# A change to a kernel

A Trainium2 kernel in raw Bass. Each change is traced through the code before it is run; then its result is given, and at the end why.

## The inputs

From the reference program:

~~~python
D_MODEL = 1024
BATCH = 1
SEQ = 512
DEPTH = 2
GRID_W = 64
CTX_LEN = 256
N_MIXERS = 4
Q_BLOCK = 128
ROPE_BASE = 10000.0
EPS = 1e-6
F32 = jnp.float32
MLA_HEADS = 16
MLA_Q_RANK = 384
MLA_KV_RANK = 256
MLA_NOPE = 64
MLA_ROPE = 32
MLA_V = 64
MLA_WIDTH = MLA_HEADS * MLA_V
GLA_HEADS = 4
GLA_DK = D_MODEL // 2
GLA_DV = D_MODEL
GLA_GATE_RANK = 16
GLA_GATE_NORM = 16.0
GLA_CHUNK = 64
GQA_HEADS = 16
GQA_KV_HEADS = 4
GQA_HEAD_DIM = 64
GQA_WIDTH = GQA_HEADS * GQA_HEAD_DIM
SSD_INNER = 2 * D_MODEL
SSD_HEAD_DIM = 64
SSD_HEADS = SSD_INNER // SSD_HEAD_DIM
SSD_GROUPS = 4
SSD_STATE = 128
SSD_CONV = 5
SSD_CHUNK = 64
SSD_XBC = SSD_INNER + 2 * SSD_GROUPS * SSD_STATE
N_EVEN = (DEPTH + 1) // 2
N_ODD = DEPTH // 2
SSM_WIDTH = D_MODEL // 4
SSM_GROUP = 16
SSM_GROUPS = SSM_WIDTH // SSM_GROUP
SSM_STATE = 64
GMLP_WIDTH = D_MODEL - SSM_WIDTH
GMLP_HEAD = 128
GMLP_HEADS = GMLP_WIDTH // GMLP_HEAD
CHUNK = 128
EVEN_IN = SSM_WIDTH + 2 * GMLP_WIDTH
CONV_WIDTH = 3
D_FF = 2816
def setup_inputs(seed=0):
    out = dict(first_inputs(seed))
    for name, value in second_inputs(seed + 1).items():
        if name != "x":
            out[name + "_2"] = value
    return out
def setup_inputs(seed=0):
    import zlib
    import numpy as np
    out = dict(_drawn_inputs(seed))
    spreads = {}
    factors = {'mla_q_norm': 8.0,
     'mla_kv_norm': 8.0,
     'gla_b_gf': 4.978,
     'gla_b_gb': 5.019,
     'gla_o_norm': 3.257,
     's5_b_glu_2': 31.568}
    for name, (base, spread) in spreads.items():
        noise = np.random.default_rng([zlib.crc32(name.encode()), seed]).standard_normal(out[name].shape)
        drawn = base * np.exp(spread * noise) if base else spread * noise
        out[name] = __import__('jax').numpy.asarray(drawn.astype(out[name].dtype))
    for name, factor in factors.items():
        out[name] = (out[name] * factor).astype(out[name].dtype)
    return out
~~~

## The kernel

This version passes the check below. Parts that the changes do not touch are left out, as marked.

~~~python
from contextlib import ExitStack
import numpy as np
import concourse.bass as bass
from concourse import mybir
D, T, TC = 1024, 512, 256
N = T + TC
P = 128
KD = D // P
TX, TCX, TN = T // P, TC // P, N // P
H, NOPE, ROPE, HV = 16, 64, 32, 64
QR, KVR = 384, 256
GH, GK, GV = 4, 128, 256
# ... lines 13 to 16 left out
GM = 6
DFF = 2816
FH = DFF // P // 2
# ... lines 20 to 23 left out
EAGER = ("up", "ch", "dn", "od")
BANKS2 = 4
VECS = [("cond", 16), ("ada_b0", 48), ("ada_b1", 48), ("norm_g0", 16), ("norm_g1", 16),
        ("final_g", 8), ("q_g", 3), ("kv_g", 2), ("b_gf", 4), ("b_gb", 4), ("o_g", 2),
        ("mix_g0", 8), ("mix_g1", 8), ("ffn_g0", 8), ("ffn_g1", 8), ("final_g2", 8),
        ("lam_re", 8), ("lam_im", 8), ("log_dt", 8), ("s5_d", 2), ("b_glu", 2), ("v_g", 6),
        ("od_w", 24), ("od_b", 8), ("ffn_w0", 132), ("ffn_w1", 132), ("ffn_b0", 44), ("ffn_b1", 44)]
VAT, _at = {}, 0
for _n, _w in VECS:
    VAT[_n] = (_at, _w)
    _at += _w
NV = _at
NORMS = [("n0", 8, D, N), ("cq", 3, QR, N), ("ckv", 2, KVR, N), ("n1", 8, D, N)]
NORMS += [(f"o{h}", 2, GV, T) for h in range(GH)]
NORMS += [(n, 8, D, T) for n in ("f1", "mix0", "ffn0", "mix1", "ffn1", "f2")]
NI = {n[0]: i for i, n in enumerate(NORMS)}
NK = [sum(n[1] for n in NORMS[:i]) for i in range(len(NORMS) + 1)]
NA = [sum(n[1] - 1 for n in NORMS[:i]) for i in range(len(NORMS) + 1)]
SPLITS = [("n0", 8), ("cq", 3), ("ckv", 2), ("attn", 8), ("n1", 8)]
SPLITS += [(f"o{h}", 2) for h in range(GH)]
SPLITS += [("mix0", 8), ("gm", 6), ("s5", 2)]
# ... lines 45 to 54 stand in the diff
NU = len(UNITS)
def unit_keys(q):
    return list(range(TN)) if q < TX else list(range(TX, TN))
LOG_EXP = "natural_log_exp_and_others"
GV_AT, GG_AT = [0, 1, 2], [3, 4]
BACK = 5
SX_AT = [[0, 1, 2], [3, 4, 5], [6, 7]]
EV_K = [2, 3, 4, 5, 6, 7, 0, 1]
def here(places, l):
    return [i for i, at in enumerate(places) if at == l]
class Plan:
    def __init__(self):
        self.index, self.free, self.first, self.count = {}, [], [], []
        self.split, self.units, self.ada = [], [], 0
        self.last = {}
        n = 0
        def tile(key, free, weights=(), again=None):
            self.index[key] = len(self.free)
            self.free.append(free)
            start = len(self.split)
            if again is not None:
                start, weights_n = self.first[self.index[again]], self.count[self.index[again]]
            else:
                weights_n = len(weights)
                for w in weights:
                    if len(self.split) % UT == 0:
                        self.units.append(("split", len(self.split) // UT))
                    self.split.append(w)
            self.first.append(start)
            self.count.append(weights_n)
            for i in range(start, start + weights_n):
                self.last[("split", i // UT)] = len(self.free) - 1
# ... lines 87 to 94 left out
        def ktiles(name, m, k=KD):
            return [(name, i, m) for i in range(k)]
        def norm(name):
            tile(("ss", name), [("n_rs", 2 * NI[name] + 1)])
# ... lines 99 to 120 left out
            tile(("S", u), [("p", u + 1)])
# ... lines 122 to 125 left out
        for u in range(NU):
# ... lines 127 to 130 left out
            if u % TN == 5:
                ada_t(*more[u // TN])
            if u + 2 < NU:
                score(u + 2)
            tile(("PT", u), [("pt", u + 1)])
            if u:
# ... lines 137 to 143 stand in the diff
        tile("r", [("gr", 1)], ktiles("gr", 0))
        def decay(h, d):
            tile((("gf", "gb")[d], h), [("g_min", 2 * h + d + 1), ("g_log", 6 * h + 3 * d + 1)])
        tile(("gq", 0), [("gq", 1)], ktiles("gin", 0))
        decay(0, 0)
        decay(0, 1)
        for h in range(GH):
            tile(("gk", h), [("gk", h + 1)], ktiles("gin", 4 + h))
            w = [("gin", k, 8 + 2 * h + m) for k in range(KD) for m in range(2)]
            for l in range(8):
                for t in here(GV_AT, l):
                    tile(("gv", h, t), [("gv", 3 * h + t + 1)], w, None if t == 0 else ("gv", h, 0))
                for m in here(GG_AT, l):
                    tile(("gg", h, m), [("gg", 2 * h + m + 1)], ktiles("gin", 16 + 2 * h + m))
                tile(("lev", h, l), [("lev", 8 * h + l + 1)])
            if h + 1 < GH:
                tile(("gq", h + 1), [("gq", h + 2)], ktiles("gin", h + 1))
# ... lines 161 to 168 left out
            norm(f"o{h}")
            if h + 1 < GH:
                decay(h + 1, 1)
        for m in range(8):
            tile(("l1", m), [("resid", RAT["l1"] + m + 1)], ktiles("wout1", m))
        norm("f1")
        norm("mix0")
        for m in range(2):
            tile(("su", m), [("su", m + 1)], ktiles("ein", m))
        for w in range(3):
            for j in SX_AT[w]:
                tile(("sx", j), [("sx", j + 1)])
            wt = [("ein", k, 8 + 2 * w + m) for k in range(KD) for m in range(2)]
            tile(("mv", w), [("mv", w + 1)], wt)
        for m in range(GM):
            tile(("mu", m), [("mu", m + 1)], ktiles("ein", 2 + m))
        for m in range(GM):
            tile(("mg", m), [("mg", m + 1)])
        for c in range(2):
            tile(("sy", c), [("sy", c + 1)])
        for c in range(2):
            tile(("glu", c), [("glu", c + 1)])
        for m in range(8):
# ... lines 192 to 210 stand in the diff
        norm("f2")
        self.nsplit = -(-len(self.split) // UT)
        self.unit_at = {u: i for i, u in enumerate(self.units)}
        self.load_after, most = [], -1
        for c in range(len(self.units)):
            if c >= RAW and self.units[c - RAW][0] == "raw":
# ... lines 217 to 219 left out
        for n, (s, c) in enumerate(zip(self.first, self.count, strict=True)):
            for i in range(s, s + c):
                self.first_use.setdefault(i // UT, n)
PLAN = Plan()
class Serial:
    def __init__(self, engine, sem, own):
        self.engine, self.sem, self.own, self.counts = engine, sem, own, {}
    def __call__(self, instruction, name=None):
        name = name or self.own
        self.counts[name] = self.counts.get(name, 0) + 1
# ... lines 230 to 236 stand in the diff
    plan = PLAN
    ctx = ExitStack()
    sems = {}
    def sem(name):
        if name not in sems:
            sems[name] = ctx.enter_context(nc.semaphore("s_" + name))
        return sems[name]
    def sb(name, shape, dt=fp32):
        return ctx.enter_context(nc.sbuf_tensor(name, [P] + shape, dt))
    def place(at, name, shape, dt=fp32):
        scope = ExitStack()
        if at:
            scope.enter_context(nc.sbuf_tensor(f"before_{name}", [P, at], fp32))
        t = scope.enter_context(nc.sbuf_tensor(name, [P] + shape, dt))
        scope.close()
        return t
    with ctx:
        PS = [ctx.enter_context(nc.psum_tensor(f"ps{i}", [P, 1024], fp32)) for i in range(BANKS2)]
        raw = sb("raw", [RAW, UT * P])
        whi, wlo = sb("whi", [CONV, UT * P], fp22), sb("wlo", [CONV, UT * P], fp22)
        X = sb("X", [KD, T])
        vec = sb("vec", [NV])
        ident, ones = sb("ident", [P]), sb("ones", [2 * P])
        hf = sb("hf", [2, N])
        sq = sb("sq", [3, N])
        acc, rstd = sb("acc", [N]), sb("rstd", [N])
        small2 = sb("small2", [2])
        eps1 = sb("eps1", [2])
# ... lines 265 to 267 left out
        CX = place(0, "CX", [KD, TC])
# ... lines 269 to 273 left out
        craw = place(28672, "craw", [5, N])
        Q, Pr, PT, K = (place(28672 + 1536 * i, n, [2, N]) for i, n in enumerate(["Q", "Pr", "PT", "K"]))
        small = place(34816, "small", [3, 8])
        Ahi, Alo = place(20992, "Ahi", [KD, N], fp22), place(27136, "Alo", [KD, N], fp22)
        gR, masks = place(33280, "gR", [N]), place(34048, "masks", [8, P])
        ghi, glo = place(2048, "ghi", [KD, T], fp22), place(6144, "glo", [KD, T], fp22)
        wg = place(10240, "wg", [2, 512])
        gv, S = place(11264, "gv", [TN, GV]), place(12800, "S", [2, 4, GV])
        ex = place(14848, "ex", [2, 2, T])
        gk, bF, nB = (place(16896 + N * i, n, [N]) for i, n in enumerate(["gk", "bF", "nB"]))
        kT = place(19200, "kT", [N])
        gG = place(19968, "gG", [2, T])
        gq, At, Am = (place(T * i, n, [T]) for i, n in enumerate(["gq", "At", "Am"]))
        edge = place(3 * T, "edge", [20])
        Fhi, Flo = place(0, "Fhi", [FH, T], fp22), place(5632, "Flo", [FH, T], fp22)
        cv = place(11264, "cv", [3, 2, T])
        tmp = place(33280, "tmp", [2, 2 * T])
        lB, lC = place(0, "lB", [2, 2, P]), place(512, "lC", [2, SG, 32])
        glw = place(1024, "glw", [2, SW])
        gmw, bs = place(1536, "gmw", [GM, P]), place(2304, "bs", [GM, P])
        U = place(3072, "U", [2, T])
        wS = place(4096, "wS", [TX, 2, SG, P])
        mst = place(12288, "mst", [TX])
# ... lines 297 to 303 stand in the diff
        decayed_kT = [kT[:, :], sq[:, 0, :]]
        wtmp = sq[:, :, :].rearrange("p a t -> p (a t)")[:, 0:2 * T]
        def v_(name, i=0, n=1):
            return vec[:, VAT[name][0] + i:VAT[name][0] + i + n]
        block = ctx.enter_context(nc.Block())
        split_at = []
        @block.sync
        def _(sy):
            ns = {}
            for c, (kind, i) in enumerate(plan.units):
                if c >= RAW:
                    was, j = plan.units[c - RAW]
                    if was == "split":
                        sy.wait_ge(sem("wlo"), j + 1)
                    else:
                        sy.wait_ge(sem("psum"), plan.last[(was, j)] + 1)
                sy.dma_start(raw[:, c % RAW, :], a["units"][c]).then_inc(sem(f"ld{c % RAW}"), 16)
            for k in range(KD):
                sy.wait_ge(sem("out"), k + 1)
                sy.dma_start(a["out"][:, k, :], X[:, k, :]).then_inc(sem("stored"), 16)
            sy.wait_ge(sem("stored"), 16 * KD)
        @block.tensor
        def _(pe):
            at = [0]
            def tile(key):
                n = plan.index[key]
                assert n == at[0], (key, n, at[0])
                at[0] += 1
                if n >= BANKS2:
                    for name, value in plan.free[n - BANKS2]:
                        pe.wait_ge(sem(name), value)
                return PS[n % BANKS2]
            def done(last):
                last.then_inc(sem("psum"), 1)
# ... lines 338 to 350 left out
            def linear(key, hi, lo, k_at, ready, cols, offset=0, ks=None, col0=0):
                ps = PS[plan.index[key] % BANKS2]
                ks = ks or list(range(plan.count[plan.index[key]]))
                for i, k in enumerate(ks):
                    if ready is not None:
                        pe.wait_ge(sem("lo"), ready + i)
                    w = tuple(weights(key, offset + i))
                    for c0, c1 in cols:
                        last = product(ps[:, col0 + c0:col0 + c1], w, (hi[:, k_at + k, c0:c1], lo[:, k_at + k, c0:c1]),
                                       i == 0, i == len(ks) - 1)
                return last
            def norm(name):
                _, k, _, n = NORMS[NI[name]]
                ps = tile(("ss", name))
                pe.wait_ge(sem("n_acc"), NA[NI[name] + 1])
                for c0 in range(0, n, T):
                    last = nc.tensor.matmul(ps[:, c0:min(n, c0 + T)], ones[:, 0:P], acc[:, c0:min(n, c0 + T)],
                                            start=True, stop=True)
                done(last)
# ... lines 370 to 385 left out
            BOTH, XO = [(0, T), (T, N)], [(0, T)]
# ... lines 387 to 408 left out
            pe.wait_ge(sem("lo"), SAT["ckv"] + 2)
# ... lines 410 to 424 left out
                ps = tile(("S", u))
# ... lines 426 to 467 left out
                ps = tile(("OT", m))
# ... lines 469 to 581 left out
            for m in range(GM):
                tile(("mu", m))
                done(linear(("mu", m), Ahi, Alo, 0, None, XO))
            for m in range(GM):
                ps = tile(("mg", m))
                pe.wait_ge(sem("mvn"), TX)
                pe.wait_ge(sem("gmw"), 1)
                for t in range(TX):
                    last = nc.tensor.matmul(ps[:, t * P:(t + 1) * P], mV[:, t, m * P:(m + 1) * P], gmw[:, m, :],
                                            start=True, stop=True)
                done(last)
            for c in range(2):
# ... lines 594 to 600 left out
                done(last)
            for c in range(2):
                ps = tile(("glu", c))
                pe.wait_ge(sem("y2"), 2)
                for k in range(2):
                    last = nc.tensor.matmul(ps[:, 0:T], glw[:, k, c * P:(c + 1) * P], U[:, k, :], start=k == 0, stop=k == 1)
# ... lines 607 to 633 stand in the diff
                tile(("od", m))
                done(linear(("od", m), Fhi, Flo, 0, SAT["od"] + 1, XO))
            ffn(1)
            norm("f2")
            assert at[0] == len(plan.free)
        @block.scalar
        def _(ac):
            for name in ("vec", "ident"):
                t = {"vec": vec, "ident": ident}[name]
                ac.dma_start(t[:, :], a[name]).then_inc(sem("consts"), 16)
            ac.dma_start(rope[:, :], a["rope"]).then_inc(sem("consts"), 16)
            ac.dma_start(eps1[:, :], a["eps1"]).then_inc(sem("consts"), 16)
            ac.dma_start(X[:, :, :], a["xT"]).then_inc(sem("xl"), 16)
            ac.dma_start(CX[:, :, :], a["ctxT"]).then_inc(sem("cl"), 16)
            nc.scalar.preload_act_table_set(LOG_EXP)
            do = Serial(ac, sem, "act")
            converted = [0]
            def convert(n):
                while converted[0] < plan.nsplit:
                    s = converted[0]
                    if s >= CONV and plan.last[("split", s - CONV)] > n:
                        break
                    c = plan.unit_at[("split", s)]
# ... lines 657 to 660 left out
                    ac.wait_ge(sem(f"ld{c % RAW}"), 16 * (c // RAW + 1))
                    if s >= CONV:
                        ac.wait_ge(sem("psum"), plan.last[("split", s - CONV)] + 1)
                    nc.scalar.activation(whi[:, s % CONV, :], raw[:, c % RAW, :], ACT.Copy).then_inc(sem("whi"), 1)
                    converted[0] += 1
                    split_at.append(n)
            def psum(key):
                n = plan.index[key]
                convert(n - 1)
                ac.wait_ge(sem("psum"), n + 1)
                if key[0] in EAGER:
                    convert(n)
                return PS[n % BANKS2]
            def act(out, in_, f, bias=None, scale=1.0, sem_name=None, accum=None):
                kw = {} if accum is None else {"accum_out": accum}
                if bias is not None:
                    kw["bias"] = bias
                do(nc.scalar.activation(out, in_, f, scale=scale, **kw), sem_name)
            def squares(name, tiles, waits):
                i = NI[name]
                for k in range(NORMS[i][1]):
                    g = NK[i] + k
                    if g >= 3:
                        g3 = g - 3
                        j = max(x for x in range(len(NORMS)) if NK[x] <= g3)
                        ac.wait_ge(sem("n_acc"), NA[j] + max(1, g3 - NK[j]))
                    for name_, value in waits(k):
                        ac.wait_ge(sem(name_), value)
                    for src, c0, c1 in tiles(k):
                        act(sq[:, g % 3, c0:c1], src, ACT.Square, sem_name="n_sq")
            def root(name):
                i = NI[name]
                _, _, width, n = NORMS[i]
                nc.scalar.preload_act_table_set(LOG_EXP)
                ps = psum(("ss", name))
                if i:
                    ac.wait_ge(sem("n_use"), i)
                act(rstd[:, 0:n], ps[:, 0:n], ACT.Ln, eps1[:, 0:1], 1.0 / width, "n_rs")
                act(rstd[:, 0:n], rstd[:, 0:n], ACT.Exp, None, -0.5, "n_rs")
            split = [0]
            def high(dst):
                ac.wait_ge(sem("hf"), split[0] + 1)
                act(dst, hf[:, split[0] % 2, 0:dst.shape[-1]], ACT.Copy, sem_name="hi")
                split[0] += 1
            ac.wait_ge(sem("consts"), 64)
            act(cnd[:, :], v_("cond", 0, 16), ACT.Silu, sem_name="cnd")
            nc.scalar.preload_act_table_set(LOG_EXP)
            ac.wait_ge(sem("xl"), 16)
            ac.wait_ge(sem("cl"), 16)
            both = lambda k: [(X[:, k, :], 0, T), (CX[:, k, :], T, N)]
            only = lambda k: [(X[:, k, :], 0, T)]
# ... lines 712 to 715 left out
            for m in range(5):
                ps = psum(("c", m))
                act(craw[:, m, :], ps[:, 0:N], ACT.Copy, sem_name="craw")
# ... lines 719 to 721 left out
            for m in range(8):
                ps = psum(("gate0", m))
                act(gate0[:, m, :], ps[:, 0:N], ACT.Silu, sem_name="gate0")
# ... lines 725 to 734 left out
            for t in range(TN):
                ps = psum(("v", t))
                act(V[:, t, :], ps[:, :], ACT.Copy, sem_name="v")
            nc.scalar.preload_act_table_set(LOG_EXP)
            sc = float(NOPE + ROPE) ** -0.5
            def qk(h):
                ps = psum(("Q", h))
                act(Q[0:64, h % 2, :], ps[0:64, 0:N], ACT.Copy, sem_name="q_nope")
                ps = psum(("K", h))
                act(K[0:64, h % 2, :], ps[0:64, 0:N], ACT.Copy, None, sc, "k_nope")
            def softmax(u):
                n = P * len(unit_keys(UNITS[u][1]))
                ps = psum(("S", u))
                if u >= 2:
                    ac.wait_ge(sem("psum"), plan.index[("PT", u - 2)] + 1)
                ac.wait_ge(sem("mx"), u + 1)
# ... lines 751 to 766 left out
            ac.dma_start(wg[0:32, :, :], a["wg"]).then_inc(sem("glc"), 16)
            ac.dma_start(masks[:, :, :], a["masks"]).then_inc(sem("glc"), 16)
# ... lines 769 to 772 left out
            act(gR[0:32, :], ps[0:32, 0:N], ACT.Copy, sem_name="gr")
# ... lines 774 to 776 left out
            def level(h, l):
                ac.wait_ge(sem("le"), 28 * h + 4 * l)
# ... lines 779 to 788 left out
            for h in range(GH):
                ps = psum(("gk", h))
                act(gk[:, :], ps[:, 0:N], ACT.Copy, sem_name="gk")
                for l in range(8):
                    for t in here(GV_AT, l):
                        ps = psum(("gv", h, t))
                        act(gv[:, 2 * t:2 * t + 2, :], ps[:, 0:T].rearrange("p (i v) -> p i v", i=2), ACT.Copy, sem_name="gv")
                    for m in here(GG_AT, l):
                        ps = psum(("gg", h, m))
                        act(gG[:, m, :], ps[:, 0:T], ACT.Copy, sem_name="gg")
                    if l < 7:
                        level(h, l + 1)
                ac.wait_ge(sem("edge"), 4 * h + 4)
                act(edge[:, 10:20], edge[:, 0:10], ACT.Exp, sem_name="kx")
# ... lines 803 to 809 left out
                act(kT[:, :], ps[:, 0:N], ACT.Copy, sem_name="kT")
# ... lines 811 to 813 left out
                act(decayed_kT[1], ps[:, 0:N], ACT.Copy, sem_name="kT")
                act(gG[:, :, :], gG[:, :, :], ACT.Silu, sem_name="gs")
                if h + 1 < GH:
                    ac.wait_ge(sem("qd"), 2 * h + 2)
                    queries(h + 1)
                for m in range(2):
                    ps = psum(("go", h, m))
                    act(ex[:, 1, m, :], ps[:, 0:T], ACT.Copy, sem_name="go")
# ... lines 822 to 830 left out
            for t, n in [(lB, "lB"), (lC, "lC"), (glw, "glw")]:
                ac.dma_start(t[tuple([slice(None)] * len(t.shape))], a[n]).then_inc(sem("s5c"), 16)
            ac.wait_ge(sem("sp_a"), 1)
            act(sp[:, 1, :], v_("log_dt", 0, 8), ACT.Exp, sem_name="sp_b")
            ac.wait_ge(sem("sp_a"), 2)
            act(sp[:, 3, :], sp[:, 2, :], ACT.Exp, sem_name="sp_b")
            ac.wait_ge(sem("sp_a"), 3)
            act(sp[:, 7, :], sp[:, 6, :], ACT.Sin, sem_name="sp_b")
            act(sp[:, 8, :], sp[:, 9, :], ACT.Sin, sem_name="sp_b")
# ... lines 840 to 843 left out
            for t, n in [(gmw, "gmw"), (bs, "bs")]:
                ac.dma_start(t[tuple([slice(None)] * len(t.shape))], a[n]).then_inc(sem("evc"), 16)
            root("f1")
            squares("mix0", only, lambda k: [("resid", RAT["f1"] + k + 1)])
            root("mix0")
            for k in range(KD):
                high(Ahi[:, k, 0:T])
            for m in range(2):
                ps = psum(("su", m))
                act(U[:, m, :], ps[:, 0:T], ACT.Copy, sem_name="su")
            for w in range(3):
# ... lines 855 to 857 left out
                act(mV[:, :, w * 256:(w + 1) * 256], ps[:, :].rearrange("p (t v) -> p t v", t=TX),
                    ACT.Gelu_apprx_tanh, sem_name="mv")
            nc.scalar.preload_act_table_set(LOG_EXP)
            for t in range(TX):
                act(hf[:, 0, 0:GM * P], mV[:, t, :], ACT.Square, None, 1.0, "mv_ss", mst[:, t:t + 1])
            act(mst[:, :], mst[:, :], ACT.Ln, eps1[:, 0:1], 1.0 / (GM * P), "mv_ss")
            act(mst[:, :], mst[:, :], ACT.Exp, None, -0.5, "mv_rs")
            for m in range(GM):
                ps = psum(("mu", m))
# ... lines 867 to 873 stand in the diff
                act(U[:, c, :], U[:, c, :], ACT.Gelu_apprx_tanh, sem_name="y2")
            for c in range(2):
# ... lines 876 to 896 stand in the diff
                                    v_(f"ffn_b{l}", c), v_(f"ffn_w{l}", 88 + c), "ca")
                        if 1 <= r <= FH:
                            j = (2 * l + f) * FH + r - 1
                            ac.wait_ge(sem("conv"), 4 * j + 4)
# ... lines 901 to 918 stand in the diff
                    ac.wait_ge(sem("ch"), m + 1)
# ... lines 920 to 928 stand in the diff
        def _(po):
            def add(h, l):
                po.wait_ge(sem("lev"), 8 * h + l + 1)
                nc.gpsimd.tensor_tensor(At[:, :], At[:, :], Am[:, :], ALU.add).then_inc(sem("ladd"), 1)
# ... lines 933 to 941 stand in the diff
                    if out is not im:
                        turned[0] += 1
                        last.then_inc(sem("turn"), 1)
                        po.wait_ge(sem("turn"), turned[0])
                last.then_inc(sem("shp"), 1)
            turned = [0]
            sums = [(plan.index[("lev", h, l)], h, l) for h in range(GH) for l in range(1, 8)]
            masked = back = False
            for s in range(plan.nsplit):
                if not back and split_at[s] > plan.index[("mg", 1)]:
# ... lines 952 to 954 left out
                while sums and sums[0][0] < split_at[s]:
                    add(*sums.pop(0)[1:])
                po.wait_ge(sem("whi"), s + 1)
                nc.gpsimd.tensor_tensor(wlo[:, s % CONV, :], raw[:, plan.unit_at[("split", s)] % RAW, :],
                                        whi[:, s % CONV, :].bitcast(fp32), ALU.subtract).then_inc(sem("wlo"), 1)
                if not masked and s * UT >= plan.first[plan.index[("mv", 0)]]:
                    masked = True
                    po.wait_ge(sem("evc"), 16 * 2)
                    nc.gpsimd.affine_select(out=gmw[:, :, :], in_=gmw[:, :, :], compare_op=ALU.is_ge, fill=0.0,
                                            base=0, pattern=[[0, GM], [1, P]], channel_multiplier=-1)\
                        .then_inc(sem("gmw"), 1)
        @block.vector
        def _(ve):
            do = Serial(ve, sem, "dve")
            TTi, TSi, STTi = nc.vector.tensor_tensor, nc.vector.tensor_scalar, nc.vector.scalar_tensor_tensor
            def tt(out, x, y, op, s=None):
                do(TTi(out, x, y, op), s)
            def ts(out, x, s1, s2, op0, op1=None, s=None):
                do(TSi(out, x, s1, s2, op0, op1) if op1 is not None else TSi(out, x, s1, None, op0), s)
            def stt(out, x, sc, y, op0, op1, s=None):
                do(STTi(out, x, sc, y, op0, op1), s)
            def psum(key):
                ve.wait_ge(sem("psum"), plan.index[key] + 1)
                return PS[plan.index[key] % BANKS2]
            ADD, SUB, MUL, MAX, MIN = ALU.add, ALU.subtract, ALU.mult, ALU.max, ALU.min
            nsq = [0]
            def sums(name):
                i = NI[name]
                _, k_, _, n = NORMS[i]
                per = 2 if name in ("n0", "n1") else 1
                if i:
                    ve.wait_ge(sem("psum"), plan.index[("ss", NORMS[i - 1][0])] + 1)
                for k in range(1, k_):
                    ve.wait_ge(sem("n_sq"), nsq[0] + per * (k + 1))
                    g = NK[i] + k
                    first = sq[:, (g - 1) % 3, 0:n] if k == 1 else acc[:, 0:n]
                    tt(acc[:, 0:n], first, sq[:, g % 3, 0:n], ADD, "n_acc")
                nsq[0] += per * k_
            made, waiting = [0], []
            def low():
                dst, i = waiting.pop(0)
                hi, lo = dst
                ve.wait_ge(sem("hi"), i + 1)
# ... lines 998 to 1002 left out
            def queued(hi, lo):
                waiting.append(((hi, lo), made[0]))
                made[0] += 1
# ... lines 1006 to 1008 left out
            def apply(name, src, gain, hi, lo, n, extra=None):
                i = NI[name]
                ve.wait_ge(sem("n_rs"), 2 * i + 2)
                for k in range(NORMS[i][1]):
                    b = to_split(n)
                    if extra is None:
                        stt(b, src(k), gain(k), rstd[:, 0:n], MUL, MUL, "hf")
                    else:
                        stt(b, src(k), gain(k), rstd[:, 0:n], MUL, MUL)
                        tt(b, b, extra(k), MUL, "hf")
                    queued(hi(k), lo(k))
                flush()
                ts(small2[:, 0:1], eps1[:, 0:1], 1.0, None, MUL, s="n_use")
            def modulated(name, layer, hi, lo):
                i = NI[name]
                ve.wait_ge(sem("n_rs"), 2 * i + 2)
                for k in range(KD):
                    b = to_split(N)
                    for c, (src, s) in enumerate([(X, slice(0, T)), (CX, slice(T, N))]):
                        tt(b[:, s], src[:, k, :], rstd[:, s], MUL)
                        ts(b[:, s], b[:, s], sc1[:, layer, 2 * k + c:2 * k + c + 1], mod[:, layer, 2 * k + c:2 * k + c + 1],
                           MUL, ADD, s="hf" if c else None)
# ... lines 1031 to 1043 left out
            ve.wait_ge(sem("consts"), 64)
# ... lines 1045 to 1052 left out
            ve.wait_ge(sem("craw"), 5)
            sums("cq")
            ps = psum("kr")
            r, r2 = slice(64, 96), slice(96, 128)
# ... lines 1057 to 1068 left out
            def q_rope(h):
                ps = psum(("Q", h))
                ve.wait_ge(sem("q_nope"), h + 1)
# ... lines 1072 to 1079 left out
            def out(u):
                h, q = UNITS[u]
                ve.wait_ge(sem("p"), u + 1)
# ... lines 1083 to 1105 left out
            for m in range(8):
                ps = psum(("OT", m))
                b = to_split(N)
                ve.wait_ge(sem("gate0"), m + 1)
# ... lines 1110 to 1112 left out
            def resid(key, m, gate=None, n_sem="resid"):
                ps = psum(key)
                if gate is None:
                    tt(X[:, m, :], ps[:, 0:T], X[:, m, :], ADD, n_sem)
                else:
                    stt(X[:, m, :], ps[:, 0:T], gate, X[:, m, :], MUL, ADD, n_sem)
# ... lines 1119 to 1124 left out
            def decay(h, d):
                ps = psum((("gf", "gb")[d], h))
                b = (bF, nB)[d]
                ve.wait_ge(sem("g_log"), 6 * h + 3 * d + 1)
                ts(b[:, :], ps[:, 0:N], v_(("b_gf", "b_gb")[d], h), 0.0, ADD, MIN, s="g_min")
                ve.wait_ge(sem("g_log"), 6 * h + 3 * d + 3)
# ... lines 1131 to 1142 left out
            for h in range(GH):
                ve.wait_ge(sem("kx"), 11 * h) if h else None
# ... lines 1145 to 1161 left out
                def masked(l):
# ... lines 1163 to 1166 left out
                    if l and h + l > 1:
                        ve.wait_ge(sem("ladd"), 7 * h + l - 1)
                    tt(dst, src, m, MUL, "lev")
                ve.wait_ge(sem("glc"), 32)
                exponents(1)
                masked(0)
                ve.wait_ge(sem("gk"), h + 1)
                for l in range(1, 8):
# ... lines 1175 to 1178 left out
                    ve.wait_ge(sem("lx"), 7 * h + l)
# ... lines 1180 to 1184 left out
                for d in range(2):
                    ve.wait_ge(sem("kx"), 11 * h + 6 + 5 * d)
                    e = ex[:, d, :, :].rearrange("p a t -> p (a t)")
                    tt(e[:, 0:N], e[:, 0:N], gk[:, :], MUL, "kd")
                for j in range(2):
                    ve.wait_ge(sem("qx"), 2 * h + j + 1)
# ... lines 1191 to 1207 left out
                ve.wait_ge(sem("gs"), h + 1)
# ... lines 1209 to 1214 left out
            ve.wait_ge(sem("s5c"), 16 * 3)
            lr, li = col(0), v_("lam_im", 0, 8)
            ts(lr, v_("lam_re", 0, 8), -1e-4, None, MIN, s="sp_a")
            ve.wait_ge(sem("sp_b"), 1)
# ... lines 1219 to 1233 left out
            ve.wait_ge(sem("sp_b"), 4)
# ... lines 1235 to 1282 left out
            ve.wait_ge(sem("n_rs"), 2 * NI["f1"] + 2)
# ... lines 1284 to 1306 left out
            for c in range(TX):
# ... lines 1308 to 1310 left out
                if c == 1:
                    ve.wait_ge(sem("mv_rs"), 1)
                    for t in range(TX):
                        ts(mV[:, t, :], mV[:, t, :], mst[:, t:t + 1], None, MUL, s="mvn")
                if c < TX - 1:
# ... lines 1316 to 1319 left out
                    tt(col(24), col(26), col(27), SUB)
                    tt(col(26), gi, ct, MUL)
                    tt(col(27), gr, st_, MUL)
                    tt(col(25), col(26), col(27), ADD)
                    for i in range(2):
                        first = wS[:, c + 1, i, :, 0]
                        tt(col(26), col(24 + i), col(3), MUL)
                        tt(first, first, col(26), ADD)
            for j in range(BACK):
                rotate(None, j, True)
            for m in range(GM):
                ps = psum(("mg", m))
                v4 = lambda y: y.rearrange("p (c t) -> p c t", c=4)
                stt(v4(tmp[:, 1, 0:T]), v4(ps[:, 0:T]), v_("v_g", m), bs[:, m:m + 1, :].to_broadcast([P, 4, P]), MUL, ADD, "mg")
# ... lines 1334 to 1340 stand in the diff
                stt(U[:, c, :], U[:, c, :], v_("s5_d", c), ps[:, 0:T], MUL, ADD, "sy")
            for c in range(2):
                ve.wait_ge(sem("glu"), c + 1)
# ... lines 1344 to 1362 stand in the diff
                                for back in (1, 2):
                                    y = cv[:, j % 3, part, back:T]
                                    stt(y, ps[:, part * T:part * T + T - back], v_(f"ffn_w{l}", 44 * (2 - back) + c), y,
                                        MUL, ADD, "conv")
                        if r_:
                            j = (2 * l + f) * FH + r_ - 1
                            ve.wait_ge(sem("se"), j + 1)
                            e = tmp[:, j % 2, 0:T]
                            b = to_split(T)
# ... lines 1372 to 1402 stand in the diff
                stt(X[:, k, :], X[:, k, :], v_("final_g2", k), rstd[:, 0:T], MUL, MUL, "out")
def _swap(w):
    return np.concatenate([w[..., 8:16], w[..., 0:8], w[..., 24:32], w[..., 16:24]], -1)
def _matrices(w):
    z = lambda *s: np.zeros(s, np.float32)
# ... lines 1408 to 1421 left out
    m["oin"], m["oout"] = w["od_w_in_2"][0], w["od_w_out_2"][0]
    for l in range(2):
        m[f"up{l}"], m[f"dn{l}"] = w["ffn_w_up_2"][l], w["ffn_w_down_2"][l]
# ... lines 1425 to 1427 left out
def _arrays(w):
# ... lines 1429 to 1480 left out
    eps1 = np.zeros((P, 2), np.float32)
# ... lines 1482 to 1502 left out
~~~

## The check

Each version is built for the chip and then run in the instruction-level simulator with its race detector on. The run must end, and the outputs must be finite and agree with the reference within bounds. A version can fail by a data race, a semaphore race, a deadlock, NaN or inf, wrong values, a read of memory that it has not written, or a refusal by the build. The simulator fills memory that was never written with NaN and refuses most reads of bytes that still belong to an earlier tile. The race detector takes semaphore waits and drains, with what follows from them, as order. Queue order serves between TensorE's matmuls and transposes, except in the row-tile case below; on another engine it does not order a compute instruction's write after an earlier compute instruction's read, whatever the distance. It also counts as data races, when nothing orders them, two engines on one PSUM bank and 32-partition quadrant, reads included; two matmuls from different row tiles of one tiling mode into one bank and quadrant; and two Pool instructions in which different Q7 cores both read or both write the same 16 partitions, the cores being counted from each operand's start partition. A wait on an engine's compute instruction covers its earlier compute instructions. Most reads of SBUF or PSUM bytes last written under another tensor's name are refused, padding included.

## Change 1, to the kernel above

~~~diff
--- before.py
+++ after.py
@@ -45,10 +45,13 @@
 for _l in range(2):
     SPLITS += ([("mix1", 8), ("od", 8)] if _l else [])
     SPLITS += [(f"ffn{_l}", 8), (f"act{_l}0", FH), (f"act{_l}1", FH)]
-SAT, _at = {}, 0
+LATE = ["ffn0", "mix1", "ffn1"]
+SAT, HAT, _at, _hat = {}, {}, 0, 0
 for _n, _w in SPLITS:
-    SAT[_n] = _at
+    SAT[_n], HAT[_n] = _at, _hat
     _at += _w
+    _hat += 0 if _n in LATE else _w
+LAT = {n: 8 * i for i, n in enumerate(LATE)}
 RESID = ["l0", "l1", "f1", "ev", "f00", "f01", "od", "f10", "f11"]
 RAT = {n: 8 * i for i, n in enumerate(RESID)}
 UNITS = [(h, q) for h in range(H) for q in range(TN)]
@@ -137,7 +140,7 @@
                 tile(("O", u - 1), [("o", u)])
         tile(("O", NU - 1), [("o", NU)])
         for m in range(8):
-            tile(("OT", m), [("hf", SAT["attn"] + m + 1)])
+            tile(("OT", m), [("hf", HAT["attn"] + m + 1)])
         for m in range(8):
             tile(("l0", m), [("residc", m + 1)], ktiles("wout0", m))
         norm("n1")
@@ -192,19 +195,21 @@
             tile(("ev", m), [("resid", RAT["ev"] + m + 1)],
                  [("eout", k, m) for k in EV_K])
         def ffn(l):
-            norm(f"ffn{l}")
             for f in range(2):
                 for j in range(FH):
                     tile(("up", l, f, j), [("conv", 4 * ((2 * l + f) * FH + j + 1))],
                          ktiles(f"up{l}", f * FH + j) + ktiles(f"up{l}", 2 * FH + f * FH + j))
+                    if f == j == 0:
+                        norm(f"ffn{l}")
                 for m in range(8):
                     tile(("dn", l, f, m), [("resid", RAT[f"f{l}{f}"] + m + 1)],
                          [(f"dn{l}", f * FH + k, m) for k in range(FH)])
         ffn(0)
-        norm("mix1")
         for m in range(8):
             tile(("ch", m), [("ch", m + 1)], ktiles("oin", 8 + m) + ktiles("oin", 16 + m))
-            tile(("bg", m), [("hf", SAT["od"] + m + 1)], ktiles("oin", m))
+            if m == 0:
+                norm("mix1")
+            tile(("bg", m), [("hf", HAT["od"] + m + 1)], ktiles("oin", m))
         for m in range(8):
             tile(("od", m), [("resid", RAT["od"] + m + 1)], ktiles("oout", m))
         ffn(1)
@@ -230,7 +235,7 @@
         instruction.then_inc(self.sem(name), 1)
         self.engine.wait_ge(self.sem(name), self.counts[name])
 def hf_of(j):
-    return SAT[f"act{j // (2 * FH)}{j // FH % 2}"] + j % FH + 1
+    return HAT[f"act{j // (2 * FH)}{j // FH % 2}"] + j % FH + 1
 def build(nc, a):
     fp32, fp22 = mybir.dt.float32, mybir.dt.float32r
     ALU, ACT, AX = mybir.AluOpType, mybir.ActivationFunctionType, mybir.AxisListType
@@ -297,7 +302,9 @@
         mV, mU = place(12544, "mV", [TX, GM * P]), place(15616, "mU", [GM, T])
         tab = place(18688, "tab", [2, SG, P])
         sp = place(20736, "sp", [32, SG])
-        spare = place(20992, "spare", [KD, N])
+        spare = place(20992, "spare", [KD, 2 * P])
+        Ehi, Elo = place(25088, "Ehi", [KD, T], fp22), place(29184, "Elo", [KD, T], fp22)
+        Bhi, Blo = place(14336, "Bhi", [KD, T], fp22), place(18432, "Blo", [KD, T], fp22)
         step = tmp[:, 0, :]
         level_ex = [ex[:, 0, :, :], ex[:, 1, :, :],
                     sq[:, :, :].rearrange("p a t -> p (a t)")[:, 0:2 * T].rearrange("p (i t) -> p i t", i=2)]
@@ -607,27 +614,29 @@
                 done(last)
             for m in range(8):
                 tile(("ev", m))
-                done(linear(("ev", m), Ahi, Alo, 0, SAT["gm"] + 1, XO, ks=EV_K))
+                done(linear(("ev", m), Ehi, Elo, 0, SAT["gm"] + 1, XO, ks=EV_K))
             def ffn(l):
-                norm(f"ffn{l}")
                 for f in range(2):
                     for j in range(FH):
                         tile(("up", l, f, j))
                         for part in range(2):
-                            last = linear(("up", l, f, j), Ahi, Alo, 0, SAT[f"ffn{l}"] + 1, XO, offset=KD * part,
+                            last = linear(("up", l, f, j), *((Ahi, Alo) if l else (Bhi, Blo)), 0, SAT[f"ffn{l}"] + 1, XO, offset=KD * part,
                                           ks=list(range(KD)), col0=T * part)
                         done(last)
+                        if f == j == 0:
+                            norm(f"ffn{l}")
                     for m in range(8):
                         tile(("dn", l, f, m))
                         done(linear(("dn", l, f, m), Fhi, Flo, 0, SAT[f"act{l}{f}"] + 1, XO))
             ffn(0)
-            norm("mix1")
             for m in range(8):
                 tile(("ch", m))
                 for part in range(2):
                     last = linear(("ch", m), Ahi, Alo, 0, SAT["mix1"] + 1, XO, offset=KD * part,
                                   ks=list(range(KD)), col0=T * part)
                 done(last)
+                if m == 0:
+                    norm("mix1")
                 tile(("bg", m))
                 done(linear(("bg", m), Ahi, Alo, 0, None, XO))
             for m in range(8):
@@ -867,7 +876,7 @@
                 act(mU[:, m, :], ps[:, 0:T], ACT.Gelu_apprx_tanh, sem_name="mu")
             for m in range(GM):
                 psum(("mg", m))
-                high(Ahi[:, 2 + m, 0:T])
+                high(Ehi[:, 2 + m, :])
             for c in range(2):
                 psum(("sy", c))
                 ac.wait_ge(sem("sy"), c + 1)
@@ -876,21 +885,32 @@
                 ps = psum(("glu", c))
                 act(tmp[:, 1, c * T:(c + 1) * T], ps[:, 0:T], ACT.Sigmoid, v_("b_glu", c), 1.0, "glu")
             for c in range(2):
-                high(Ahi[:, c, 0:T])
-            for m in range(8):
-                psum(("ev", m))
-            def ffn(l, before):
-                squares(f"ffn{l}", only, lambda k: [("resid", RAT[before] + k + 1)])
-                root(f"ffn{l}")
-                for k in range(KD):
-                    high(Ahi[:, k, 0:T])
+                high(Ehi[:, c, :])
+            def feed(name, gain, end, before, hi):
+                i = NI[name]
+                def ahead(k):
+                    ac.wait_ge(sem("resid"), RAT[before] + k + 1)
+                    act(hi[:, k, 0:T], X[:, k, :], ACT.Copy, None, v_(gain, k), "ah")
+                    g3 = NK[i] + k - 3
+                    j = max(x for x in range(len(NORMS)) if NK[x] <= g3)
+                    ac.wait_ge(sem("n_acc"), NA[j] + max(1, g3 - NK[j]))
+                    act(sq[:, (g3 + 3) % 3, 0:T], X[:, k, :], ACT.Square, sem_name="n_sq")
+                for m in range(8):
+                    psum((*end, m))
+                    if m:
+                        ahead(m - 1)
+                ahead(7)
+            def ffn(l):
                 for f in range(2):
                     for r in range(FH + 2):
                         if r < FH:
                             ps = psum(("up", l, f, r))
+                            if f == r == 0:
+                                root(f"ffn{l}")
                             j = (2 * l + f) * FH + r
                             if j >= 3:
                                 ac.wait_ge(sem("hf"), hf_of(j - 3))
+                            ac.wait_ge(sem("scaled"), j + 1)
                             for part in range(2):
                                 c = (part * 2 + f) * FH + r
                                 act(cv[:, j % 3, part, :], ps[:, part * T:(part + 1) * T], ACT.Identity,
@@ -901,18 +921,20 @@
                             act(tmp[:, j % 2, 0:T], cv[:, j % 3, 0, :], ACT.Silu, sem_name="se")
                         if r >= 2:
                             high(Fhi[:, r - 2, :])
-                    for m in range(8):
-                        psum(("dn", l, f, m))
-            ffn(0, "ev")
-            squares("mix1", only, lambda k: [("resid", RAT["f01"] + k + 1)])
-            root("mix1")
-            for k in range(KD):
-                high(Ahi[:, k, 0:T])
+                    if f == 0:
+                        for m in range(8):
+                            psum(("dn", l, f, m))
+            feed("ffn0", "ffn_g0", ("ev",), "ev", Bhi)
+            ffn(0)
+            feed("mix1", "mix_g1", ("dn", 0, 1), "f01", Ahi)
             for r in range(10):
                 if r < 8:
                     ps = psum(("ch", r))
+                    if r == 0:
+                        root("mix1")
                     if r >= 3:
-                        ac.wait_ge(sem("hf"), SAT["od"] + r - 2)
+                        ac.wait_ge(sem("hf"), HAT["od"] + r - 2)
+                    ac.wait_ge(sem("squared"), r + 1)
                     act(cv[:, r % 3, 0, :], ps[:, 0:T], ACT.Copy, sem_name="oc")
                 if 1 <= r <= 8:
                     m = r - 1
@@ -920,9 +942,10 @@
                     act(tmp[:, m % 2, 0:T], cv[:, m % 3, 1, :], ACT.Identity, v_("od_b", m), v_("od_w", 16 + m), "oa")
                 if r >= 2:
                     high(Fhi[:, r - 2, :])
+            feed("ffn1", "ffn_g1", ("od",), "od", Ahi)
+            ffn(1)
             for m in range(8):
-                psum(("od", m))
-            ffn(1, "od")
+                psum(("dn", 1, 1, m))
             squares("f2", only, lambda k: [("resid", RAT["f11"] + k + 1)])
             root("f2")
         @block.gpsimd
@@ -933,9 +956,10 @@
                 po.wait_ge(sem("ladd"), 7 * h + l)
             def turn_back(j):
                 po.wait_ge(sem("scan"), 1)
+                po.wait_ge(sem("psum"), plan.index[("mu", GM - 1)] + 1)
                 cs, sn = (tab[:, i, j:j + 1, :].to_broadcast([P, TX, P]) for i in range(2))
                 re, im = (wS[:, :, i, j, :] for i in range(2))
-                rc, ic, rs, is_ = (spare[:, i:i + TX, c:c + P] for i in (0, TX) for c in (T, T + P))
+                rc, ic, rs, is_ = (spare[:, i:i + TX, c:c + P] for i in (0, TX) for c in (0, P))
                 for out, x, y, op in [(rc, re, cs, ALU.mult), (rs, re, sn, ALU.mult), (ic, im, cs, ALU.mult),
                                       (is_, im, sn, ALU.mult), (re, rc, is_, ALU.subtract), (im, ic, rs, ALU.add)]:
                     last = nc.gpsimd.tensor_tensor(out, x, y, op)
@@ -1334,7 +1358,7 @@
                 ve.wait_ge(sem("mu"), m + 1)
                 b = to_split(T)
                 tt(b, tmp[:, 1, 0:T], mU[:, m, :], MUL, "hf")
-                queued(Ahi[:, 2 + m, 0:T], Alo[:, 2 + m, 0:T])
+                queued(Ehi[:, 2 + m, :], Elo[:, 2 + m, :])
             flush()
             for c in range(2):
                 ps = psum(("sy", c))
@@ -1344,19 +1368,42 @@
                 e = tmp[:, 1, c * T:(c + 1) * T]
                 b = to_split(T)
                 tt(b, e, U[:, c, :], MUL, "hf")
-                queued(Ahi[:, c, 0:T], Alo[:, c, 0:T])
+                queued(Ehi[:, c, :], Elo[:, c, :])
             flush()
-            for m in range(8):
-                resid(("ev", m), m)
+            def feed(name, gain, end, hi, lo):
+                i = NI[name]
+                ve.wait_ge(sem("psum"), plan.index[("ss", NORMS[i - 1][0])] + 1)
+                def ahead(k):
+                    ve.wait_ge(sem("ah"), LAT[name] + k + 1)
+                    stt(lo[:, k, 0:T], X[:, k, :], v_(gain, k), hi[:, k, 0:T].bitcast(fp32), MUL, SUB, "lo")
+                    if k:
+                        ve.wait_ge(sem("n_sq"), nsq[0] + k + 1)
+                        g = NK[i] + k
+                        first = sq[:, (g - 1) % 3, 0:T] if k == 1 else acc[:, 0:T]
+                        tt(acc[:, 0:T], first, sq[:, g % 3, 0:T], ADD, "n_acc")
+                for m in range(8):
+                    resid((*end, m), m)
+                    if m:
+                        ahead(m - 1)
+                ahead(7)
+                nsq[0] += 8
+            def used():
+                ts(small2[:, 0:1], eps1[:, 0:1], 1.0, None, MUL, s="n_use")
+            def scaled(ps, name):
+                r2 = rstd[:, 0:T].rearrange("p (o t) -> p o t", o=1).to_broadcast([P, 2, T])
+                both = ps[:, :].rearrange("p (o t) -> p o t", o=2)
+                tt(both, both, r2, MUL, name)
             def ffn(l):
-                sums(f"ffn{l}")
-                apply(f"ffn{l}", lambda k: X[:, k, :], lambda k: v_(f"ffn_g{l}", k), lambda k: Ahi[:, k, 0:T],
-                      lambda k: Alo[:, k, 0:T], T)
                 for f in range(2):
                     for r_ in range(FH + 1):
                         if r_ < FH:
                             ps = psum(("up", l, f, r_))
                             j = (2 * l + f) * FH + r_
+                            if f == r_ == 0:
+                                ve.wait_ge(sem("n_rs"), 2 * NI[f"ffn{l}"] + 2)
+                            scaled(ps, "scaled")
+                            if f == 1 and r_ == FH - 1:
+                                used()
                             for part in range(2):
                                 ve.wait_ge(sem("ca"), 2 * j + part + 1)
                                 c = (part * 2 + f) * FH + r_
@@ -1372,31 +1419,37 @@
                             tt(b, e, cv[:, j % 3, 1, :], MUL, "hf")
                             queued(Fhi[:, r_ - 1, :], Flo[:, r_ - 1, :])
                     flush()
-                    for m in range(8):
-                        resid(("dn", l, f, m), m)
+                    if f == 0:
+                        for m in range(8):
+                            resid(("dn", l, f, m), m)
+            feed("ffn0", "ffn_g0", ("ev",), Bhi, Blo)
             ffn(0)
-            sums("mix1")
-            apply("mix1", lambda k: X[:, k, :], lambda k: v_("mix_g1", k), lambda k: Ahi[:, k, 0:T],
-                  lambda k: Alo[:, k, 0:T], T)
+            feed("mix1", "mix_g1", ("dn", 0, 1), Ahi, Alo)
             for r_ in range(9):
                 if r_ < 8:
                     ps = psum(("ch", r_))
+                    if r_ == 0:
+                        ve.wait_ge(sem("n_rs"), 2 * NI["mix1"] + 2)
+                    scaled(ps, "squared")
                     ve.wait_ge(sem("oc"), r_ + 1)
                     tt(cv[:, r_ % 3, 1, :], cv[:, r_ % 3, 0, :], ps[:, T:2 * T], MUL, "ch")
                 if r_:
                     m = r_ - 1
+                    ps = psum(("bg", m))
+                    tt(ps[:, 0:T], ps[:, 0:T], rstd[:, 0:T], MUL)
                     ve.wait_ge(sem("oa"), m + 1)
-                    ps = psum(("bg", m))
                     for back in (1, 2):
                         y = tmp[:, m % 2, back:T]
                         stt(y, cv[:, m % 3, 1, 0:T - back], v_("od_w", 8 * (2 - back) + m), y, MUL, ADD)
                     b = to_split(T)
                     tt(b, tmp[:, m % 2, 0:T], ps[:, 0:T], MUL, "hf")
                     queued(Fhi[:, m, :], Flo[:, m, :])
+            used()
             flush()
+            feed("ffn1", "ffn_g1", ("od",), Ahi, Alo)
+            ffn(1)
             for m in range(8):
-                resid(("od", m), m)
-            ffn(1)
+                resid(("dn", 1, 1, m), m)
             sums("f2")
             ve.wait_ge(sem("n_rs"), 2 * NI["f2"] + 2)
             for k in range(KD):
~~~

### Trace

1. Hunks in diff order.
 - `HAT` counts splits without ffn0, mix1 and ffn1; `LAT` is 0, 8, 16.
 - Plan: "OT", "bg" and `hf_of` move to `HAT`; the ss tile moves behind the first "up" or "ch".
 - Buffers: `spare` becomes [8,256]; Ehi/Elo and Bhi/Blo are new.
 - PE: ev reads Ehi, ffn 0 reads Bhi, and norm comes after the first tile.
 - ACT: `feed`, late `root`, waits on "scaled" and "squared".
 - Pool: a wait on mu, and new spare columns.
 - DVE: `feed`, `used`, `scaled`, and the bg scaling.

2. Addresses, in fp32 words:
 - Ahi 20992–27136, Alo 27136–33280.
 - Ehi 25088–29184, Elo 29184–33280, tmp from 33280.
 - cv 11264–14336, Bhi 14336–18432, Blo 18432–22528.
 - mV 12544–15616, mU 15616–18688, tab 18688–20736, sp 20736–20992, spare 20992–23040.
 E and B are disjoint, B starts where cv ends, E ends where tmp starts, and spare misses E. The maximum extent does not grow.

3. Does `turn_back` overwrite Ahi rows that PE still reads? Spare now covers whole words of Ahi rows 0–2. Pool waits `plan.index[("mu", GM - 1)] + 1`, after the last product using Ahi for mix0. DVE's subtractions from Ahi precede PE's "lo" waits. Can this wait deadlock? The turn is emitted when `split_at[s] > plan.index[("mg", 1)]`, so the wlo of earlier splits, the mu weights among them, is already issued. mu needs nothing from the turn. The four slices are `[0:4]` or `[4:8]` by `0:P` or `P:2P`, inside [8,256]. Any use of spare in unprinted lines cannot be judged.

4. Ehi writes: ACT calls `psum(("mg", m))` before `high(Ehi[...])`, so mu, the last reader of Ahi/Alo, has completed. Elo follows "hi". Six gm rows go to 2–7 and two s5 rows to 0–1; PE reads with EV_K and `SAT["gm"] + 1`, the same order.

5. Bhi lands on mV, mU; Blo on mU, tab, sp, spare. ACT's first Bhi write waits `resid` for ev 0, after DVE's mg reads of mU and after PE's mg reads of mV. DVE's Blo write comes after ev products, hence after sy. The sy waits on Pool's "shp" are left out, but their position before ev is unchanged. DVE's own reads of sp end through `Serial`, which waits for every instruction. Each B row is written entirely before PE waits `SAT["ffn0"] + 1 + i`, so no foreign bytes are read.

6. Counters. The "hi" and "hf" pair skips LATE in both `high` and `queued`, matching HAT: act00 starts 8 below its SAT. The "lo" increments come in order gm, s5, ffn0, act00, act01, mix1, od, ffn1; each `flush()` precedes the next `feed`, matching SAT. "ah" reaches 8, 16, 24, matching LAT. "n_sq" grows 8 per feed, as `nsq[0] += 8`.

7. Does `feed` lock up? ACT goes psum 0, psum 1, ahead 0; DVE goes resid 0, resid 1, ahead 0. ACT ahead(3) waits n_acc NA+1, given by DVE ahead(1), which needs only "ah" 2 and n_sq base+2. ACT ahead(7) has g3 at k=4 and waits NA+4, given by DVE ahead(4). ACT k=2 waits the previous norm's last sum, already made. No cycle. The sq slot `(g3+3)%3` equals g%3. DVE's acc is guarded by the previous ss tile's psum wait.

8. X: ACT reads X[k] for "ah" and Square after resid k+1. DVE's next writes of X are in dn, and it has waited n_sq through base+8, which covers those reads.

9. PSUM and plan order. With up 0 at n, ss is n+1, up 1 n+2, up 2 n+3, up 3 n+4. PE's up 0 needs weights ACT converts in `psum`, then ss needs all of n_acc, already owed by DVE feed. ACT takes up 0, then `root`; DVE takes up 0, waits n_rs 2i+2, then scales. up 3 needs conv 4 of up 0, reachable. For ch: ch 0 n, ss n+1, bg 0 n+2, ch 1 n+3; bg 1 needs "ch" 1, ch 2 needs n_rs. ACT's `psum(ch 1)` converts up to bg 0 before waiting. It closes.

10. Is there a bank conflict in `scaled`? DVE multiplies both halves in place; ACT waits "scaled" j+1 or "squared" r+1 before reading. DVE then waits "ca" 2j+1 and touches only part 0, while ACT is on part 1, at column 512, another 2 KiB bank. For ch, DVE waits "oc". bg is touched by DVE alone and is freed by its "hf". One PSUM tensor input, the other in SBUF, fp32 output: the Trainium skill's PSUM page allows VectorE one PSUM input and 4-byte writes. The broadcast `[P, 2, T]` has the form already used for bs.

11. Is rstd overwritten early? `root` waits n_use ≥ i. `used()` comes after the scaling of up f=1, r=10, and for mix1 after the last bg scaling. Each norm adds one, so root mix1 waits for ffn0's last use, and f2 for ffn1's.

12. Ahi in `feed("mix1")` overlaps Blo and Ehi, last read before dn(0,1). ACT starts after psum of dn(0,1,1). `feed("ffn1")` rewrites Ahi after psum of od 1, past bg 7. PE reads only columns 0:T, written as Ahi.

13. Values. hi rounds gain·X, lo takes the remainder. The products are linear, and rstd varies by token only, identical on all partitions through `ones`. up is scaled before bias and convolution; both halves of ch are scaled, and bg too. The result equals normalising first. Copy with a per-partition scale: the Trainium skill's ScalarE page gives scale as a pointer operand, and the code already passes one to Identity.

14. The removed `psum` loops over dn(1,1) and od reappear in the tail and in `feed`, so weight conversion still advances. The ffn's f=0 loops stay.

15. No printed line yields a fault. The riskiest access is Blo/Bhi and spare over shared bytes; the mu wait in `turn_back` and the resid wait in `ahead` close it. Remaining doubt lies in left-out lines using spare, "lo" or SAT. The forecast is a pass.

Verdict before the run: it passes the check (chance of passing: 80 in 100).

### Result

The version passed the check. It also gave the right result on a Trainium2 chip.

## Why change 1 passed

A near version failed with a data race:

~~~text
RaceCondition: Single-core race (core 0)
WRITE(spare) without proper synchronization with prior op READ(Ahi) which is PE instruction #5233, but this WRITE is only synchronized with PE instructions through #5206.
Prior Instruction I-7192 :  PE Matmult out=[dt.float32@ps0_set:[[1024, 128], [1, 512]]] in=[dt.float32r@Ahi_set:[[6144, 128], [1, 512]], dt.float32r@wlo_set+1024:[[3072, 128], [1, 128]]] start_tensor_calc=False stop_tensor_calc=False tile_size=(128, 128) tile_position=(0, 0) 
[cut]
~~~

From that version to this one:

~~~diff
--- before.py
+++ after.py
@@ -957,4 +957,5 @@
             def turn_back(j):
                 po.wait_ge(sem("scan"), 1)
+                po.wait_ge(sem("psum"), plan.index[("mu", GM - 1)] + 1)
                 cs, sn = (tab[:, i, j:j + 1, :].to_broadcast([P, TX, P]) for i in range(2))
                 re, im = (wS[:, :, i, j, :] for i in range(2))
~~~

The weakest place is `spare`. Before the change it was `[KD, N]`, and `turn_back` used only columns `T` to `T + 2 * P` of its rows. It started with `Ahi` at word 20992 and had the same 768-word rows, so it missed the columns 0 to 512 that `XO` products read. Now `[KD, 2 * P]` fills words 20992–23040, inside `Ahi` rows 0 to 2, read columns included.

`turn_back` writes those words from Pool while PE may still run products on `Ahi`. The line that orders them is `po.wait_ge(sem("psum"), plan.index[("mu", GM - 1)] + 1)`: the last `mu` tile is the last reader of `Ahi` before Pool's write.

The near version differs by that line alone. The message names the pair, WRITE(spare) against READ(Ahi) by PE #5233, with order only through #5206. The read is 512 columns from the start of `Ahi` against `wlo`, likely a `mu` product. Issuing the turn after `split_at[s] > plan.index[("mg", 1)]` places it in Pool's stream but waits on no such matmul.

The deciding rule is the check's, that waits give order between engines; the Trainium skill's architecture overview likewise calls unsynchronized access to the same memory a real hazard. The near version on a chip: not run.

The trace in hindsight. The forecast was right. Step 3 decided it: it saw `spare` move onto `Ahi` rows, named the `mu` wait as the guard, and showed that the wait cannot lock up because the `mu` splits are issued on Pool earlier. One detail is false: step 8 puts DVE's next writes of `X` in `dn`, but after the `mix1` feed they come with the `od` tiles, inside `feed("ffn1", ...)`. DVE has waited `n_sq` through base+8 there too, so the conclusion of step 8 holds. Steps 3 and 5 leaned on left-out lines, other uses of `spare` and the position of the `shp` waits. The pass settles both for the checker, and the right result on the chip agrees. Step 15's remaining doubt over unseen uses of "lo" and `SAT` is settled in the same way.

To carry over. When a scratch tile that shares addresses with a matmul operand is reshaped, recompute which words both touch: an old layout may have been safe only because its columns missed those read, and the new one, if it meets them, then needs a wait that covers the operand's last reader.
